# A change to a kernel

A Trainium2 kernel in raw Bass. Each change is traced through the code before it is run; then its result is given, and at the end why.

## The inputs

From the reference program:

~~~python
D_MODEL = 1024
BATCH = 1
SEQ = 512
DEPTH = 2
RMS_EPS = 1e-6
ROPE_THETA = 500000.0
HEAD_DIM = 64
ROPE_DIMS = HEAD_DIM // 4
Q_BLOCK = 128
NEG_INF = -1e30
MLSTM_HEADS = 4
MLSTM_HEAD_DIM = D_MODEL // 2 // MLSTM_HEADS
MLSTM_W = MLSTM_HEADS * MLSTM_HEAD_DIM
MLSTM_CHUNK = 64
CONV_WIDTH = 4
DIFF_HEADS = 4
DIFF_HEAD_DIM = D_MODEL // 2 // DIFF_HEADS // 2
DIFF_W = DIFF_HEADS * 2 * DIFF_HEAD_DIM
NSA_HEADS = D_MODEL // HEAD_DIM
NSA_KV_HEADS = 4
NSA_HEAD_DIM = HEAD_DIM
NSA_Q_W = NSA_HEADS * NSA_HEAD_DIM
NSA_KV_W = NSA_KV_HEADS * NSA_HEAD_DIM
CMP_BLOCK = 32
CMP_STRIDE = 16
CMP_HIDDEN = 256
SEL_BLOCK = 64
N_SEL = 6
N_LOCAL = 2
WINDOW = 256
NSA_Q_BLOCK = 32
FORCE_SCORE = 1e4
FFN_HIDDEN = -(-8 * D_MODEL // (3 * 256)) * 256
EVEN_SPLITS = (2 * MLSTM_W, MLSTM_W, MLSTM_W, MLSTM_HEADS, MLSTM_HEADS, DIFF_W, DIFF_W, DIFF_W)
ODD_SPLITS = (NSA_Q_W,) + (NSA_KV_W,) * 6 + (3 * NSA_HEADS,)
kernel_name = "hybrid_mlstm_diffattn_nsa_swiglu"
~~~

The reference program's inputs, by name, type and shape:

~~~text
x: float32 [1, 512, 1024]
l0_mix_norm: float32 [1024]
l0_w_in: float32 [1024, 3592]
l0_conv_w: float32 [4, 1024]
l0_b_igate: float32 [4]
l0_b_fgate: float32 [4]
l0_mlstm_norm: float32 [4, 128]
l0_lam_q1: float32 [64]
l0_lam_k1: float32 [64]
l0_lam_q2: float32 [64]
l0_lam_k2: float32 [64]
l0_diff_norm: float32 [4, 128]
l0_w_out: float32 [1024, 1024]
l0_ffn_norm: float32 [1024]
l0_w_gate: float32 [1024, 2816]
l0_w_up: float32 [1024, 2816]
l0_w_down: float32 [2816, 1024]
l1_mix_norm: float32 [1024]
l1_w_in: float32 [1024, 2608]
l1_cmp_pos_k: float32 [32, 64]
l1_cmp_w1_k: float32 [2048, 256]
l1_cmp_w2_k: float32 [256, 64]
l1_cmp_pos_v: float32 [32, 64]
l1_cmp_w1_v: float32 [2048, 256]
l1_cmp_w2_v: float32 [256, 64]
l1_b_gate: float32 [16, 3]
l1_w_out: float32 [1024, 1024]
l1_ffn_norm: float32 [1024]
l1_w_gate: float32 [1024, 2816]
l1_w_up: float32 [1024, 2816]
l1_w_down: float32 [2816, 1024]
final_norm: float32 [1024]
~~~

## The kernel

This version passes the check below. Parts that the changes do not touch are left out, as marked.

~~~python
from contextlib import ExitStack
import concourse.bass as bass
from concourse import mybir
ALU = mybir.AluOpType
ACT = mybir.ActivationFunctionType
AX = mybir.AxisListType
F32 = mybir.dt.float32
F32R = mybir.dt.float32r
P = 128
D = 1024
T = 512
KT = D // P
TT = T // P
# ... lines 14 to 18 left out
GROUPS, HEADS, HD = 4, 16, 64
NSEL = 6
NCMP, CPAD = 31, 32
# ... lines 22 to 29 left out
C_CONV, C_MLN, C_DFN, C_POSK, C_POSV, PROWS = 40, 72, 76, 80, 96, 112
GAIN = [0, 8, 16, 24, 32]
K_IDENT, K_ONES, K_ROPEC, K_ROPES, K_CAUSAL, K_WIN = 0, 128, 256, 768, 1280, 1792
K_CADD, K_VIS, K_TRI, K_SEL, K_KLT, K_SA, K_SB, K_HALF, K_END = 2176, 2304, 2336, 2464, 2976, 3040, 3048, 3056, 3088
# ... lines 34 to 47 left out
    col = np.arange(P)
# ... lines 49 to 76 left out
UNIT_LIST = (L0_UNITS + run("WO0", 8) + run("UP0", 2 * HT) + run("DN0", 16) + L1_UNITS
             + run("WO1", 8) + run("UP1", 2 * HT) + run("DN1", 16))
UNITS = len(UNIT_LIST)
AT = {unit: u for u, unit in enumerate(UNIT_LIST)}
FIRST = {name: AT[name, 0] for name, _ in UNIT_LIST}
# ... lines 82 to 104 left out
    bank, used, nxt, turn = {}, [0] * 8, 0, 0
# ... lines 106 to 108 left out
        elif kind in ("UP0", "UP1"):
# ... lines 110 to 118 left out
        elif kind in ("QD", "KD", "QK", "O"):
# ... lines 120 to 128 left out
        bank[kind, k] = (b, used[b])
# ... lines 130 to 173 left out
    before = ROUNDS[k - 1]
# ... lines 175 to 193 left out
TAKE_OF = {first + k: t for t, (first, count) in enumerate(TAKES) for k in range(count)}
def takes_in(k):
    return [t for t, (first, _) in enumerate(TAKES) if first in sets_in(k)]
# ... lines 197 to 203 left out
TURN_AT = {turn: p for p, turn in enumerate(TURNS)}
# ... lines 205 to 207 left out
def gain_at(n, m, it=0):
    c = GAIN[n] + m
    return slice(c, c + 1) if isinstance(it, int) else bass.ds(it * 2 + c, 1)
def tile_at(m, it=0, step=2):
    return slice(m * T, (m + 1) * T) if isinstance(it, int) else bass.ds(it * (step * T) + m * T, T)
def trunk(nc, A, consts, out):
    with ExitStack() as ctx:
        at = [(nc.sbuf_base + 31) // 32 * 32]
        def place(name, width, dt=F32, offset=None):
            o = at[0] if offset is None else offset
            if offset is None:
                at[0] += (4 * width + 31) // 32 * 32
            return nc.alloc_sbuf_tensor_at(name, [P, width], dt, offset=o)[:, :]
        sems = {}
        def S(name):
            if name not in sems:
                sems[name] = ctx.enter_context(nc.semaphore(name))
            return sems[name]
        kc = place("shape_constants", K_END)
        par = place("feature_params", PROWS)
        hT = place("residual", KT * T)
        y_at = at[0]
        yh = place("y_high", KT * T, F32R)
        yl = place("y_low", KT * T, F32R)
        rinv = place("rinv", T)
        raw = [place(f"raw{s}", UNIT) for s in range(RAW)]
        wh = [place(f"w_high{s}", UNIT, F32R) for s in range(SPL)]
        wl = [place(f"w_low{s}", UNIT, F32R) for s in range(SPL)]
        tmp = [place(f"work{s}", 516) for s in range(4)]
        rcol = place("rcol", 4)
        msq = place("msq", 4)
        ssx = place("ssx", 4)
        bif = place("bias_if", 2)
        bgate = place("bias_gate", 48)
        lams = place("lam_sums", 2)
        lame = place("lam_exps", 2)
        neglam = place("neg_lambda", 4)
        w2k = place("w2k", 256)
        w2v = place("w2v", 128)
        ucol = place("u_col", 16)
        densq = place("den_sq", 4)
        em2col = place("exp_neg2m_col", 16)
        hss = place("head_sumsq", 32)
        hrc = place("head_rms", 32)
        gates = place("gates", 192)
# ... lines 253 to 260 stand in the diff
        def row(name, first, rows, dt=F32):
            return place(name, rows * T, dt, arena + 4 * first * T)
        qk = row("qk_m", 0, 8)
        vm = place("v_m", 4 * VMW, F32, arena + 4 * 8 * T)
        so = row("sig_o", 13, 4)
        qd = row("q_d", 17, 4)
        kd = row("k_d", 21, 4)
        vd = row("v_d", 25, 4)
        sn = [row(f"step{s}", 29 + s, 1) for s in range(8)]
        decay = [row("decay0", 13, 3), row("decay1", 29, 3), row("decay2", 25, 4)]
        nmb = row("neg_m_rows", 37, 4)
        pT = [row(f"diff_probs_T{s}", 41 + s, 1) for s in range(2)]
        osb = [place(f"head_rows{s}", P, F32, arena + 4 * (43 * T + s * P)) for s in range(2)]
        osq = place("head_squares", P, F32, arena + 4 * (43 * T + 2 * P))
# ... lines 275 to 285 left out
        qraw = row("q_raw", 0, 8)
        gpre = row("gate_pre", 31, 1)[0:48, :]
# ... lines 288 to 297 left out
        sr = [row(f"score{s}", r, 1) for s, r in enumerate((6, 41, 7, 40, 36, 37, 38, 39))]
        eT = [place(f"probs_T{s}", 8 * T, F32, y_at + 4 * 8 * T * s) for s in range(2)]
        osum = [row(f"branch_sums{s}", 42 + s, 1) for s in range(2)]
        vcb = row("vc_blocks", 42, 2)
        vhid = [row(f"v_hidden{s}", 28 + s, 1) for s in range(2)]
        cT = [row(f"cmp_probs_T{i}", 36 + i, 1) for i in range(TT)]
        hrow = row("hidden_rows", 30, 1)
        hg = place("h_gained", KT * T, F32, y_at)
        oh, ol = row("o_high", 8, 8, F32R), row("o_low", 16, 8, F32R)
        orow = place("out_rows", KT * T, F32, y_at + 4 * KT * T)
        abank = [ctx.enter_context(nc.psum_tensor(f"acc{b}", [P, T], F32)) for b in range(ABANKS)]
        aux = ctx.enter_context(nc.psum_tensor("aux", [P, 4, T], F32))
        ident = kc[:, K_IDENT:K_IDENT + P]
        ones = kc[:, K_ONES:K_ONES + P]
        ropec, ropes = kc[:, K_ROPEC:K_ROPEC + T], kc[:, K_ROPES:K_ROPES + T]
# ... lines 313 to 336 left out
        w1 = {"C1K": rows("l1_cmp_w1_k"), "C1V": rows("l1_cmp_w1_v")}
        def ps(tile):
            b = BANK[tile][0]
            return abank[b] if b < ABANKS else aux[:, b - ABANKS, :]
        def col(m, n=P):
            return slice(m * n, (m + 1) * n)
        def tcol(m):
            return slice(m * T, (m + 1) * T)
        def bank_free(tile):
            return S(f"bank_free{BANK[tile][0]}")
        def wait_bank(eng, tile, it=0, per=0):
            n = BANK[tile][1]
            if n:
                eng.wait_ge(bank_free(tile), n + it * per)
        def wait_taken(eng, tile, it=0, per=0):
            eng.wait_ge(bank_free(tile), BANK[tile][1] + 1 + it * per)
# ... lines 353 to 362 left out
        def split_high(act, u, it=0, per=0):
# ... lines 364 to 380 left out
            act.activation(dst, src, ACT.Copy).then_inc(S("split_high"), 1)
# ... lines 382 to 409 left out
        def take_probs(eng, t):
# ... lines 411 to 418 left out
            if on_act(t):
                eng.activation(dst, src, ACT.Copy).then_inc(S("probs_by_act"), 1)
# ... lines 421 to 426 left out
        def _(sp):
            sp.dma_start(kc[:, 0:256], consts[:, 0:256]).then_inc(S("ident_in"), 16)
# ... lines 429 to 473 left out
            sp.dma_start(kc[:, 256:K_END], consts[:, 256:K_END]).then_inc(S("consts_in"), 16)
# ... lines 475 to 484 left out
            sp.wait_ge(S("out_done"), 16 * TT)
        @block.tensor
        def _(pe):
# ... lines 488 to 508 left out
            def token_unit(u, tiles, j, fresh=False, behind=None):
                s = u % SPL
                unit_split(u)
                for i, tile in enumerate(tiles):
                    if j == 0:
                        wait_bank(pe, tile)
                    for kk in range(2):
                        k = 2 * j + kk
                        if fresh and i == 0:
                            pe.wait_ge(S("y_low"), k + 1)
                        y = slice(k * T + i * P, k * T + (i + 1) * P)
                        mm = mm3(ps(tile)[:, :], yh[:, y], yl[:, y], wh[s][:, tcol(kk)], wl[s][:, tcol(kk)],
                                 k == 0, k == KT - 1)
                    if i == TT - 1:
                        mm.then_inc(S("unit_done"), 1)
                    elif u == AT["VSW", 3]:
                        mm.then_inc(S("rows_done"), 1)
                    if behind:
                        behind(i)
# ... lines 528 to 601 left out
            pe.transpose(aux[:, 1, 0:8], prow[0:8, 0:P], ident[0:8, 0:8]).then_inc(S("gain_turned"), 1)
# ... lines 603 to 625 left out
            def scores(n):
                m, h, i = step(n)
                if m == 0:
                    if i == 0:
                        pe.wait_ge(S("rope_done"), 3 * (2 * h + 2))
# ... lines 631 to 680 left out
            def head_turn(n):
# ... lines 682 to 684 left out
                pe.transpose(TR, osb[n % 2], ident).then_inc(S("o_turned"), 1)
# ... lines 686 to 731 left out
            def ffn(layer):
# ... lines 733 to 744 left out
                def down_unit(c, it):
                    u, tile, half = u0 + c, (dn, c // 2), c % 2
# ... lines 747 to 749 left out
                    pe.wait_ge(S("ffn_low"), HT * layer + (HT - 6 if half == 0 else HT))
# ... lines 751 to 767 left out
            def last_tile(u0):
# ... lines 769 to 798 left out
                for i in range(TT):
# ... lines 800 to 816 left out
            u = FIRST["KC"]
# ... lines 818 to 821 left out
            for m in range(2):
                feature_unit(FIRST["VC"] + m, ("VC", m))
            def hidden_unit(name, j):
                u = AT[name, j]
                unit_split(u)
                if name == "C1V" and j == 0:
                    pe.wait_ge(S("hidden_taken"), 1)
                for cc in range(4):
                    c = 4 * j + cc
                    pe.wait_ge(S("cmp_low"), CHUNKS * (name == "C1V") + c + 1)
# ... lines 832 to 836 left out
            def hidden_turn(name):
                v = name == "C1V"
                pe.wait_ge(S("hidden_taken"), 1 + v)
                for hc in range(2):
                    mm = pe.transpose(aux[:, 3, hc * P:hc * P + CCOLS],
                                      hrow[0:CCOLS, 256 * v + hc * P:256 * v + (hc + 1) * P], ident[0:CCOLS, 0:CCOLS])
                mm.then_inc(S("hidden_turned"), 1)
# ... lines 844 to 852 left out
            hidden_turn("C1K")
            feature_unit(AT["Q", 4], ("Q", 4))
            pe.wait_ge(S("hidden_in"), 1)
            pe.wait_ge(S("pads"), 1)
            pe.wait_ge(S("small_in"), 13 * 16)
            wait_bank(pe, ("KCD", 0))
            for hc in range(2):
                mm = pe.matmul(ps(("KCD", 0))[:, 0:P], w2k[:, col(hc)], hid[:, col(hc)],
                               start=(hc == 0), stop=(hc == 1))
            mm.then_inc(S("kc_product"), 1)
            for j in range(3):
# ... lines 864 to 887 stand in the diff
            def cmp_sum(i):
                pe.wait_ge(S("c_probsT"), i + 1)
                if i == 0:
                    pe.wait_ge(S("vcb"), 1)
                for g in range(GROUPS):
                    tile = ("OC", 2 * i + g // 2)
                    if g % 2 == 0:
                        wait_bank(pe, tile)
                    mm = pe.matmul(ps(tile)[:, col(g % 2, 256)], cT[i][:, col(g)], vcb[:, col(g, 256)],
                                   start=True, stop=True)
                    if g % 2:
                        mm.then_inc(S("c_sum"), 1)
            def set_scores(n):
                i, win, h = set_of(n)
                keys = set_keys(i, win)
                a = slice(64 * (h % 2), 64 * (h % 2) + 64)
                if n >= 4:
                    pe.wait_ge(S("s_max"), maxima_before(n))
                elif n >= 2:
                    for k in range(4):
                        wait_taken(pe, ("VSW", k))
                else:
                    pe.wait_ge(S("c_masked"), TT)
# ... lines 911 to 942 stand in the diff
                    pe.wait_ge(S("c_probsT"), TT)
                elif p == 2:
                    wait_taken(pe, ("OC", 7))
                else:
                    kind, k = TURNS[p - 3]
                    if kind == "probs":
                        wait_probs(pe, k)
                    else:
                        pe.wait_ge(S("sums_taken"), k + 1)
            def take_turn(t):
                first, count = TAKES[t]
                wait_turn_bank(("probs", t))
                for n in range(first, first + count):
                    pe.wait_ge(S("s_exp"), n + 1)
                    c, probs = turn_column(n), probs_at(n)
                    for s in range(batch_tiles(n // 8)):
                        mm = pe.transpose(turn_bank(("probs", t))[:, c + s * P:c + (s + 1) * P], probs[:, col(s)], ident)
                    mm.then_inc(S("s_turned"), 1)
            def set_values(b, s):
# ... lines 962 to 968 left out
                for g in range(2):
                    v = (keys.start // P + s) * T + 256 * win + (h // 4 + g) * HD
                    mm = pe.matmul(ps(("OB", b))[64 * g:64 * g + 64, :].rearrange("p (h q) -> p h q", q=P),
                                   vsw[:, v:v + HD], probs[:, 4 * g:4 * g + 4, col(s)],
# ... lines 973 to 975 left out
            def sums_turn(b):
                wait_taken(pe, ("OB", b))
                wait_turn_bank(("sums", b))
                for a in range(4):
                    mm = pe.transpose(turn_bank(("sums", b))[:, col(a)], osum[b % 2][:, col(a)], ident)
                mm.then_inc(S("sums_turned"), 1)
            def rows_turn(q):
                i, half = TT - 1 - q // 2, q % 2
                pe.wait_ge(S("o_added"), 8 if i >= 2 else 12 if i == 1 else 15 + half)
# ... lines 985 to 988 left out
                for m in range(4):
                    f = i * D + (4 * half + m) * P
                    mm = pe.transpose(SCORE[q % 4][:, col(m)], oacc[:, f:f + P], ident)
                mm.then_inc(S("rows_turned"), 1)
            cmp_sum(0)
            set_scores(2)
            set_scores(3)
            cmp_sum(1)
            cmp_sum(2)
            for k in range(1, END_ROUND):
                for n in sets_in(k):
                    if n == 6:
                        cmp_sum(3)
                    set_scores(n)
# ... lines 1003 to 1014 left out
            u = FIRST["WO1"]
            unit_split(u)
            wait_bank(pe, ("WO1", 0))
            for first, end in ((P, T), (0, P)):
                pe.wait_ge(S("mix_low"), MIXED + (6 if first else 8))
                for k in range(KT):
                    f = slice(k * T + first, k * T + end)
# ... lines 1022 to 1034 left out
        def _(act):
            def norm_y(n, m, it=0):
                act.activation(yh[:, tile_at(m, it)], hT[:, tile_at(m, it)], ACT.Copy,
                               scale=par[:, gain_at(n, m, it)]).then_inc(S("y_high"), 1)
# ... lines 1039 to 1042 left out
            def norm_rows(n):
                act.wait_ge(S("norm_rows"), n + 1)
                act.activation(rinv, aux[:, 1, :], ACT.Copy).then_inc(S("rinv"), 1)
            def taken_scaled(dst, tile, i):
                act.activation(dst, ps(tile)[:, :], ACT.Copy, scale=rcol[:, i:i + 1]).then_inc(bank_free(tile), 1)
# ... lines 1048 to 1058 left out
            def rows_taken(i):
                b = 2 * i + 1
                act.wait_ge(S("x_turned"), b + 1)
                act.activation(hT.rearrange("p (m t) -> p m t", t=T)[:, 4:8, col(i)],
                               ps(("X", b))[:, :].rearrange("p (m t) -> p m t", t=P), ACT.Copy)\
                   .then_inc(bank_free(("X", b)), 1)
            def first_y(i):
                wait_taken(act, ("X", 2 * i))
                for m in range(2):
                    f = slice(m * T + i * P, m * T + (i + 1) * P)
                    act.activation(yh[:, f], hT[:, f], ACT.Copy, scale=par[:, gain_at(0, m)])\
                       .then_inc(S("y_tile_high" if i < TT - 1 else "y_high"), 1)
            rows_taken(0)
            act.wait_ge(S("raw_in0"), 16)
            act.activation(wh[0][:, 0:T], raw[0][:, 0:T], ACT.Copy).then_inc(S("first_high"), 1)
            act.activation(wh[0][:, T:2 * T], raw[0][:, T:2 * T], ACT.Copy).then_inc(S("split_high"), 1)
# ... lines 1075 to 1088 left out
            for i in range(TT):
# ... lines 1090 to 1096 left out
            def post(u):
                name, j = stage_of(u)
                if name in ("VM", "VD") and j == 3:
                    wait_unit(act, u)
                    for i in (0, 2):
                        act.activation(v_dst(name, i), ps((name, i))[:, :].rearrange("p (h n) -> p h n", n=P), ACT.Copy,
                                       scale=rcol[:, i:i + 1]).then_inc(bank_free((name, i)), 1)
                    if name == "VM":
                        act.wait_ge(S("negM_rows"), 4)
                        act.activation(nmb[:, tcol(3)], aux[:, 0, :], ACT.Copy).then_inc(S("negM_taken"), 1)
                elif name == "IF":
# ... lines 1108 to 1110 left out
                    act.activation(grow[0:4, 0:T], grow[0:4, 0:T], ACT.Exp, scale=-1.0).then_inc(S("f_soft"), 1)
# ... lines 1112 to 1116 left out
                elif name == "VM" and j == 2:
                    act.wait_ge(S("u_col"), 1)
                    act.activation(em2col, aux[:, 0, 16:32], ACT.Exp, scale=2.0).then_inc(S("exp_negm"), 1)
                    for h in range(3):
                        act.wait_ge(S("negM_rows"), h + 1)
                        act.activation(nmb[:, tcol(h)], aux[:, 1 + h, :], ACT.Copy).then_inc(S("negM_taken"), 1)
# ... lines 1123 to 1125 left out
                    norm_y(n, j)
                    if j == 7:
                        split_high(act, u + SPL)
                    square(n, j)
                elif name == "KC" and j == 0:
                    norm_rows(2)
                elif name in ("Q", "KS", "KW", "VC"):
                    if (name, j) == ("Q", 3):
                        act.wait_ge(S("hidden_turned"), 1)
                        act.activation(hid.rearrange("p (k g n) -> p k g n", k=2, n=CPAD)[:, :, :, 0:NCMP],
                                       aux[:, 3, 0:256].rearrange("p (k m) -> p k m", m=P)[:, :, 0:CCOLS]
# ... lines 1137 to 1143 stand in the diff
                        duplicate_keys(DUP_AT.index((name, j)))
                elif name in ("C1K", "C1V") and j == 3:
                    wait_unit(act, u)
                    act.activation(hrow[0:CCOLS, col(name == "C1V", 256)], aux[0:CCOLS, 2, 0:256], ACT.Silu)\
                       .then_inc(S("hidden_taken"), 1)
                    if name == "C1V":
                        cmp_exp(1)
                elif name == "GT":
                    cmp_exp(0)
                elif name == "VSW":
                    if j == 0:
                        act.wait_ge(S("hidden_turned"), 2)
                        act.wait_ge(S("v_hidden_zero"), 2)
                        for hc in range(2):
                            turned = aux[:, 3, hc * P:hc * P + CCOLS].rearrange("p (g n) -> p g n", n=NCMP)
                            act.activation(vhid[hc].rearrange("p (g h n) -> p g h n", h=4, n=CPAD)[:, :, :, 0:NCMP],
                                           turned.unsqueeze(2).to_broadcast([P, GROUPS, 4, NCMP]), ACT.Copy)\
                               .then_inc(S("hidden_in"), 1)
                    if j == 1:
                        act.wait_ge(S("gates_added"), 1)
# ... lines 1164 to 1171 left out
            def duplicate_keys(k):
                r = 8 + k
                act.wait_ge(S("rope_done"), 3 * r + 3)
                dst = ksd if k < 2 else kwd
                for g in range(2):
                    for half in range(2):
                        o = act.activation(dst[64 * half:64 * half + 64, tcol(2 * (k % 2) + g)],
                                           tmp[r % 2][64 * g:64 * g + 64, 0:T], ACT.Copy)
                o.then_inc(S("dup_done"), 1)
            def cmp_exp(i):
                act.wait_ge(S("c_shifted"), i + 1)
                act.activation(tmp[i % 2][:, 0:T], tmp[i % 2][:, 0:T], ACT.Exp, scale=HD ** -0.5)\
                   .then_inc(S("c_exp"), 1)
            def cmp_take(i):
                act.wait_ge(S("c_turned"), i + 1)
                act.activation(cT[i], aux[:, 2, :], ACT.Copy).then_inc(S("c_probsT"), 1)
# ... lines 1188 to 1197 left out
            def ffn_post(layer, t, c, it=0):
# ... lines 1199 to 1203 left out
                else:
                    act.wait_ge(S("ffn_prod"), n + 1 + it * per)
                    act.wait_ge(S("par_ready"), 1)
                    act.activation(Gh[:, tile_at(t, it, 2)], tmp[2 * (t % 2) + 1][:, 0:T], ACT.Copy)\
                       .then_inc(S("ffn_high"), 1)
            def down_post(layer, m, it=0):
# ... lines 1210 to 1214 left out
                else:
                    act.activation(hg[:, tile_at(m, it)], hT[:, tile_at(m, it)], ACT.Copy,
                                   scale=par[:, gain_at(n, m, it)]).then_inc(S("gained"), 1)
                square(n, m, it)
            def ffn(layer):
                u0, n = FIRST[f"UP{layer}"], 1 + 2 * layer
# ... lines 1221 to 1255 left out
            def take_probs_T(n):
# ... lines 1257 to 1260 left out
                act.activation(pT[n % 2][:, 0:w], aux[:, 3, 0:w], ACT.Copy).then_inc(S("d_probsT"), 1)
# ... lines 1262 to 1292 left out
            for s in range(SLOTS):
# ... lines 1294 to 1298 left out
                if name == "QK":
# ... lines 1300 to 1303 left out
                    act.activation(tmp[2 + q % 2][:, 0:T], tmp[q % 2][:, 3:3 + T], ACT.Copy,
                                   scale=par[:, C_CONV + 24 + j:C_CONV + 25 + j]).then_inc(S("conv_first"), 1)
# ... lines 1306 to 1334 left out
            def rows_high(q):
                i, half = TT - 1 - q // 2, q % 2
# ... lines 1337 to 1340 left out
            def take_sums(b):
# ... lines 1342 to 1344 left out
                act.activation(osum[b % 2], ps(("OB", b))[:, :], ACT.Copy).then_inc(bank_free(("OB", b)), 1)
# ... lines 1346 to 1352 left out
            for k in range(END_ROUND + 1):
# ... lines 1354 to 1358 left out
                behind = (0, 1) if len(sets) == 4 else (1, 3)
# ... lines 1360 to 1374 left out
            for h in range(2):
# ... lines 1376 to 1384 left out
                for i in (2 * h, 2 * h + 1):
                    act.wait_ge(S("fin_high"), i + 1)
                    act.activation(orow[:, i * D + T:i * D + 2 * T], FIN[i][1][:, :], ACT.Copy,
                                   scale=rcol[:, i:i + 1]).then_inc(S("out_high"), 1)
        @block.vector
        def _(dve):
# ... lines 1391 to 1396 left out
            def mean_square(n):
                if n == 0:
                    dve.wait_ge(S("x_sq"), TT)
# ... lines 1400 to 1403 left out
                dve.tensor_scalar(msq, src, 1.0 / D, EPS, ALU.mult, ALU.add).then_inc(S("msq"), 1)
            def norm_diag(n):
                dve.wait_ge(S("rcol"), n + 1)
                dve.tensor_tensor(tmp[3][:, 0:T].rearrange("p (i t) -> p i t", t=P),
                                  ident.unsqueeze(1).to_broadcast([P, TT, P]),
                                  rcol.unsqueeze(2).to_broadcast([P, TT, P]), ALU.mult).then_inc(S("norm_diag"), 1)
            def take(dst, tile, it=0, per=0, lo=0, hi=P, cols=slice(0, T)):
                return dve.tensor_tensor(dst, ps(tile)[lo:hi, cols], rinv[lo:hi, cols], ALU.mult)
            def rows_taken(i):
                b = 2 * i
                dve.wait_ge(S("x_turned"), b + 1)
                dve.tensor_copy(hT.rearrange("p (m t) -> p m t", t=T)[:, 0:4, col(i)],
                                ps(("X", b))[:, :].rearrange("p (m t) -> p m t", t=P)).then_inc(bank_free(("X", b)), 1)
            def first_low(i, m):
# ... lines 1418 to 1422 left out
                dve.scalar_tensor_tensor(out=yl[:, f], in0=hT[:, f], scalar=par[:, gain_at(0, m)],
                                         in1=yh[:, f].bitcast(F32), op0=ALU.mult, op1=ALU.subtract)\
                   .then_inc(S("y_tile_low" if i < TT - 1 else "y_low"), 1)
            def first_weights(half):
                dve.wait_ge(S("split_high" if half else "first_high"), 1)
                c = tcol(half)
                dve.tensor_tensor(wl[0][:, c], raw[0][:, c], wh[0][:, c].bitcast(F32), ALU.subtract)\
                   .then_inc(S("split_low" if half else "first_low"), 1)
            dve.memset(tmp[3][:, 0:256], 1.0).then_inc(S("warm_in"), 1)
            dve.memset(hid, 0.0).then_inc(S("pads"), 1)
# ... lines 1433 to 1451 left out
            dve.tensor_copy(par[:, 8:PROWS], ps(("PAR", 0))[:, 8:PROWS]).then_inc(bank_free(("PAR", 0)), 1)
# ... lines 1453 to 1464 left out
            def lam_sums():
                for k in range(2):
                    a = lamv[:, 128 * k:128 * k + 64]
                    dve.tensor_tensor_reduce(a, a, lamv[:, 128 * k + 64:128 * k + 128], 1.0, 0.0, ALU.mult, ALU.add,
                                             lams[:, k:k + 1]).then_inc(S("lam_sums"), 1)
            def lam_full():
                dve.wait_ge(S("lam_exps"), 1)
                dve.tensor_scalar(neglam[:, 0:1], lame[:, 1:2], lame[:, 0:1], -LAM_INIT, ALU.subtract, ALU.add)\
# ... lines 1473 to 1475 left out
            def rope_steps(r, src, dst, entries):
                s, a, b = S("rope_done"), tmp[r % 2][:, 0:T], tmp[2 + r % 2][:, 0:T]
# ... lines 1478 to 1487 left out
                dve.tensor_tensor(dst, a, b, ALU.add).then_inc(s, 1)
                for e in entries[2:]:
                    cmp_low(e)
            def rope_first_key():
                s, a, b = S("rope_done"), tmp[1][:, 0:T], tmp[3][:, 0:T]
# ... lines 1493 to 1497 left out
                dve.tensor_tensor(kd[:, 0:T], a, b, ALU.add).then_inc(s, 1)
            def post(u):
# ... lines 1500 to 1502 left out
                elif name == "IF":
                    wait_unit(dve, u)
                    dve.wait_ge(S("small_in"), 13 * 16)
                    dve.tensor_tensor(gsum, ps(("IF", 0))[0:64, :], rinv[0:64, :], ALU.mult)
                    dve.tensor_tensor(godd, ps(("IF", 0))[64:128, :], rinv[64:128, :], ALU.mult)\
                       .then_inc(bank_free(("IF", 0)), 1)
                    wait_taken(dve, ("IF", 0))
                    dve.scalar_tensor_tensor(out=fpre, in0=gsum[32:36, :], scalar=bif[32:36, 1:2], in1=godd[32:36, :],
                                             op0=ALU.add, op1=ALU.add).then_inc(S("f_pre"), 1)
                    dve.tensor_tensor(ipre, gsum[0:4, :], godd[0:4, :], ALU.add).then_inc(S("i_pre"), 1)
                elif name == "VM" and j == 1:
                    lam_sums()
                elif name == "VM" and j == 2:
                    dve.wait_ge(S("gate_cols"), 1)
                    dve.tensor_copy(ucol, aux[:, 0, 0:16]).then_inc(S("u_col"), 1)
                    lam_full()
                elif name in ("VM", "VD") and j == 3:
                    wait_unit(dve, u)
                    for i in (1, 3):
                        dve.tensor_scalar(v_dst(name, i), ps((name, i))[:, :].rearrange("p (h n) -> p h n", n=P),
                                          rcol[:, i:i + 1], None, ALU.mult).then_inc(bank_free((name, i)), 1)
# ... lines 1524 to 1538 stand in the diff
                        dve.wait_ge(S("vc_zero"), 1)
                        for h in range(4):
                            a = slice(32 * h, 32 * h + 32)
# ... lines 1542 to 1547 stand in the diff
                    dve.wait_ge(S("rope_done"), 3 * r)
                    if r >= 10:
                        dve.wait_ge(S("dup_done"), r - 9)
                    take(tmp[r % 2][:, 0:T], (name, j)).then_inc(bank_free((name, j)), 1)
                    wait_taken(dve, (name, j))
                    rope_steps(r, tmp[r % 2][:, 0:T], tmp[r % 2][:, 0:T], cmp_entries((name, j)))
                elif name == "Q":
                    wait_unit(dve, u)
                    r = 12 + j
                    take(qraw[:, tcol(j)], ("Q", j)).then_inc(bank_free(("Q", j)), 1)
                    wait_taken(dve, ("Q", j))
                    dve.wait_ge(S("rope_done"), 3 * r)
                    if j < 2:
                        dve.wait_ge(S("dup_done"), 3 + j)
                    rope_steps(r, qraw[:, tcol(j)], qrot[:, tcol(j)], cmp_entries((name, j)))
                    if j == 2:
                        for hc in range(2):
                            dve.memset(vhid[hc], 0.0).then_inc(S("v_hidden_zero"), 1)
                elif name in ("KC", "VC"):
# ... lines 1567 to 1572 left out
                    for g in range(2):
                        rows_ = slice(64 * g, 64 * g + 64)
                        for half in range(2):
                            o = dve.tensor_tensor(dst[64 * half:64 * half + 64,
                                                      (2 * j + g) * T:(2 * j + g + 1) * T - half],
                                                  ps((name, j))[rows_, half:T], rinv[rows_, half:T], ALU.mult)
                    o.then_inc(bank_free((name, j)), 1)
                    for e in cmp_entries((name, j)):
                        cmp_low(e)
                elif name == "GT":
                    wait_unit(dve, u)
                    take(gpre, ("GT", 0), hi=48).then_inc(bank_free(("GT", 0)), 1)
                    dve.wait_ge(S("rope_done"), 57)
                    cmp_shift(0)
# ... lines 1587 to 1595 stand in the diff
                       .then_inc(bank_free((name, j)), 1)
                    norm_low(1 + 2 * int(name[2]), j)
                    if j == 7:
                        split_low(dve, u + SPL)
            def token_take(u, dst):
                name, _ = stage_of(u)
                dve.wait_ge(S("rows_done"), 2)
                for i in (1, 3):
                    if i == 3:
                        wait_unit(dve, u)
                    dve.tensor_scalar(dst[:, tcol(i)], ps((name, i))[:, :], rcol[:, i:i + 1], None, ALU.mult)\
                       .then_inc(bank_free((name, i)), 1)
            def cmp_shift(i):
                x3 = tmp[i % 2][:, 0:T].rearrange("p (h n) -> p h n", n=CPAD)
# ... lines 1610 to 1619 stand in the diff
                dve.tensor_tensor(x3, x3, nmx.unsqueeze(2).to_broadcast([P, 16, CPAD]), ALU.subtract)\
                   .then_inc(S("c_shifted"), 1)
            def cmp_probs(i):
                x3 = tmp[i % 2][:, 0:T].rearrange("p (h n) -> p h n", n=CPAD)
                dve.wait_ge(S("c_exp"), i + 1)
                dve.tensor_reduce(rsum, x3, AX.X, ALU.add).then_inc(S("c_rsum"), 1)
                dve.wait_ge(S("c_rsum"), i + 1)
                dve.reciprocal(coef, rsum).then_inc(S("c_coef"), 1)
                if i == 0:
                    dve.tensor_tensor(x3, x3, kc[:, K_VIS:K_VIS + CPAD].unsqueeze(1).to_broadcast([P, 16, CPAD]),
                                      ALU.mult).then_inc(S("c_cut"), 1)
                    dve.wait_ge(S("c_cut"), 1)
                dve.wait_ge(S("c_coef"), i + 1)
                dve.tensor_tensor(x3, x3, coef.unsqueeze(2).to_broadcast([P, 16, CPAD]), ALU.mult)\
                   .then_inc(S("c_probs"), 1)
            def cmp_low(e):
                v, c = e // CHUNKS, e % CHUNKS
                k = slice(c * CCOLS, (c + 1) * CCOLS)
                dve.wait_ge(S("cmp_high"), e + 1)
                dve.scalar_tensor_tensor(out=kpl[:, k].rearrange("p (g n) -> p g n", n=NCMP), in0=cmp_view(v, c),
                                         scalar=par[:, C_POSK + e:C_POSK + e + 1],
                                         in1=kph[:, k].bitcast(F32).rearrange("p (g n) -> p g n", n=NCMP),
                                         op0=ALU.add, op1=ALU.subtract).then_inc(S("cmp_low"), 1)
            def gate_rows():
# ... lines 1644 to 1650 left out
                dve.tensor_tensor_scan(g[2], g[7], g[1], 0.0, ALU.mult, ALU.add).then_inc(s, 1)
                dve.wait_ge(s, 3)
                dve.wait_ge(S("i_pre"), 1)
                dve.scalar_tensor_tensor(out=g[3], in0=ipre, scalar=bif[0:4, 0:1], in1=g[2],
                                         op0=ALU.add, op1=ALU.subtract).then_inc(s, 1)
# ... lines 1656 to 1661 left out
            def ffn_post(layer, t, c, it=0):
                n = HT * layer + t
                tile = (f"UP{layer}", 2 * t + c)
                wait_unit(dve, FIRST[f"UP{layer}"] + 2 * t + c, it, 4)
                if c == 0:
                    if t >= 2:
                        dve.wait_ge(S("ffn_prod"), n - 1 + it * 2)
                    take(tmp[2 * (t % 2)][:, 0:T], tile).then_inc(bank_free(tile), 1)
                    if t >= 1:
                        ffn_low(layer, t - 1, it)
                else:
                    take(tmp[2 * (t % 2) + 1][:, 0:T], tile).then_inc(bank_free(tile), 1)
# ... lines 1674 to 1677 left out
            def down_post(layer, m, it=0):
                wait_unit(dve, FIRST[f"DN{layer}"] + 2 * m + 1, it, 4)
                tile = (f"DN{layer}", m)
                dve.tensor_tensor(hT[:, tile_at(m, it, 2)], ps(tile)[:, :], hT[:, tile_at(m, it, 2)], ALU.add)\
                   .then_inc(bank_free(tile), 1)
                if layer == 0:
                    norm_low(2, m, it)
            def ffn(layer):
                u0, n = FIRST[f"UP{layer}"], 1 + 2 * layer
# ... lines 1687 to 1714 left out
            def head_mean(n):
                m, h, i = step(n)
                dve.wait_ge(S("o_sq"), n + 1)
                if m == 0:
                    r0 = rsum[:, 2 * (n % 8):2 * (n % 8) + 1]
                    dve.scalar_tensor_tensor(out=hss[:, n:n + 1], in0=r0, scalar=r0, in1=hss[:, n:n + 1],
                                             op0=ALU.mult, op1=ALU.add).then_inc(S("o_mean"), 1)
                else:
# ... lines 1723 to 1728 left out
                    dve.tensor_tensor(hss[:, n:n + 1], hss[:, n:n + 1], d2, ALU.add).then_inc(S("o_mean"), 1)
# ... lines 1730 to 1739 left out
            def diff_mix(n):
# ... lines 1741 to 1749 left out
                dve.scalar_tensor_tensor(out=a, in0=b, scalar=coef[:, c + 1:c + 2], in1=a,
                                         op0=ALU.mult, op1=ALU.add).then_inc(S("d_mix"), 1)
# ... lines 1752 to 1790 left out
            for s in range(SLOTS):
# ... lines 1792 to 1797 left out
                if name in ("QD", "KD"):
                    if s >= 2:
                        dve.wait_ge(S("rope_done"), 3 * (s - 1))
                    take(tmp[s % 2][:, 0:T], (name, j)).then_inc(bank_free((name, j)), 1)
# ... lines 1802 to 1805 left out
                elif name == "QK":
                    q = s - 8
                    if q < 2:
                        dve.wait_ge(S("rope_done"), 21 + 3 * q)
                        dve.memset(tmp[q][:, 0:3], 0.0).then_inc(S("cin_pad"), 1)
                    take(tmp[q % 2][:, 3:3 + T], (name, j)).then_inc(bank_free((name, j)), 1)
                else:
                    take(so[:, tcol(j)], (name, j)).then_inc(bank_free((name, j)), 1)
# ... lines 1814 to 1816 left out
                if name == "QK":
# ... lines 1818 to 1821 left out
                    for k in (2, 1, 0):
                        if k < 2:
                            dve.wait_ge(S("conv"), 3 * q + 2 - k)
                        dve.scalar_tensor_tensor(out=acc, in0=tmp[q % 2][:, k:k + T],
                                                 scalar=par[:, C_CONV + 8 * k + j:C_CONV + 8 * k + j + 1], in1=acc,
                                                 op0=ALU.mult, op1=ALU.add).then_inc(S("conv"), 1)
# ... lines 1828 to 1853 left out
            def select_step(k):
# ... lines 1855 to 1860 left out
                other = s3.unsqueeze(2).to_broadcast([P, 4, 8, 8])
# ... lines 1862 to 1868 left out
                elif k == 1:
                    dve.tensor_reduce(imp, j4[:, :, 0:3], AX.X, ALU.add).then_inc(s, 1)
# ... lines 1871 to 1873 left out
                elif k == 3:
                    dve.scalar_tensor_tensor(out=i8, in0=ph.rearrange("p (g j r) -> p g j r", j=8, r=4)[:, :, 0:7, 3],
                                             scalar=0.5, in1=i8, op0=ALU.mult, op1=ALU.add).then_inc(s, 1)
# ... lines 1877 to 1893 left out
                elif k == 9:
                    dve.tensor_tensor(gt, gt, eq, ALU.add).then_inc(s, 1)
                elif k == 10:
                    dve.tensor_reduce(rank, gt.rearrange("p (b k) -> p b k", k=8), AX.X, ALU.add).then_inc(s, 1)
                else:
                    dve.tensor_scalar(selb, rank, NSEL - 0.5, -BIG, ALU.is_ge, ALU.mult).then_inc(s, 1)
            def cmp_out(i):
                dve.wait_ge(S("gates"), 1)
                for half in range(2):
                    tile = ("OC", 2 * i + half)
                    dve.wait_ge(S("c_sum"), 2 * i + half + 1)
                    g = gate_of(i, half, 0)
                    dve.tensor_tensor(oacc[:, i * D + half * T:i * D + (half + 1) * T].rearrange("p (h d) -> p h d", d=HD),
                                      ps(tile)[:, :].rearrange("p (h d) -> p h d", d=HD),
                                      g.unsqueeze(2).to_broadcast([P, 8, HD]), ALU.mult).then_inc(bank_free(tile), 1)
            def set_max(n):
# ... lines 1910 to 1922 left out
                dve.tensor_tensor_reduce(probs_at(n), scores_at(n), mask, -(HD ** -0.5), BIG,
                                         ALU.add, ALU.min, nmx[:, n % 16:n % 16 + 1]).then_inc(S("s_max"), 1)
# ... lines 1925 to 1945 left out
            def rows_low(q):
                i, half = TT - 1 - q // 2, q % 2
# ... lines 1948 to 1952 left out
            for k in range(END_ROUND + 1):
# ... lines 1954 to 1959 left out
                behind = (2, 3) if len(sets) == 4 else (4, 7)
# ... lines 1961 to 1982 left out
            for h in range(2):
                tokens = slice(256 * h, 256 * h + 256)
                dve.wait_ge(S("half_done"), h + 1)
                dve.tensor_tensor(hT[:, 7 * T + 256 * h:7 * T + 256 * h + 256], ps(("DN1", 7 - h))[:, tokens],
                                  hT[:, 7 * T + 256 * h:7 * T + 256 * h + 256], ALU.add).then_inc(S("half_added"), 1)
                dve.wait_ge(S("half_cols"), h + 1)
                dve.tensor_scalar(msq[:, 2 * h:2 * h + 2],
                                  aux[:, 0, 4 * h:4 * h + 4].rearrange("p (i w) -> p i w", w=2)[:, :, 0],
                                  1.0 / D, EPS, ALU.mult, ALU.add).then_inc(S("msq"), 1)
# ... lines 1992 to 1997 left out
        def _(pool):
# ... lines 1999 to 2002 left out
            pool.dma_start(bif[0:4, 0:1], A["l0_b_igate"].unsqueeze(1)).then_inc(S("small_in"), 16)
            pool.dma_start(bif[32:36, 1:2], A["l0_b_fgate"].unsqueeze(1)).then_inc(S("small_in"), 16)
# ... lines 2005 to 2008 left out
            for hc in range(2):
                for dup in range(2):
                    pool.dma_start(w2k[:, hc * P + dup * HD:hc * P + (dup + 1) * HD],
                                  A["l1_cmp_w2_k"][hc * P:(hc + 1) * P, :]).then_inc(S("small_in"), 16)
# ... lines 2013 to 2017 left out
            def rope(r, src, dst):
# ... lines 2019 to 2024 left out
                pool.tensor_tensor(dst, a, b, ALU.add).then_inc(s, 1)
# ... lines 2026 to 2113 left out
            for b in range(NSETS // 8):
# ... lines 2115 to 2121 left out
                pool.tensor_tensor(o, o, tmp[b % 2][:, 0:T], ALU.add).then_inc(S("o_added"), 1)
# ... lines 2123 to 2126 left out
            for h in range(2):
                half = slice(2 * h, 2 * h + 2)
                pool.wait_ge(S("msq"), 4 + h + 1)
                pool.tensor_tensor(rcol[:, half], msq[:, half], neghalf[:, half], ALU.pow).then_inc(S("out_scale"), 1)
# ... lines 2131 to 2152 left out
~~~

## The check

Each version is built for the chip and then run in the instruction-level simulator with its race detector on. The run must end, and the outputs must be finite and agree with the reference within bounds. A version can fail by a data race, a semaphore race, a deadlock, NaN or inf, wrong values, a read of memory that it has not written, or a refusal by the build. The simulator fills memory that was never written with NaN and refuses most reads of bytes that still belong to an earlier tile.

## Change 1, to the kernel above

~~~diff
--- before.py
+++ after.py
@@ -253,8 +253,8 @@
         nmx = place("neg_max", 16)
         rsum = place("row_sum", 16)
         coef = place("coef", 16)
-        kcd = place("kc_dup", 128)
         hid = place("cmp_hidden", 256)
+        kcd = hid
         neghalf = place("neg_half", 32)
         arena = (at[0] + 127) // 128 * 128
         assert arena + 4 * 2 * HT * T <= nc.sbuf_usable_end, (arena + 4 * 2 * HT * T, nc.sbuf_usable_end)
@@ -864,24 +864,22 @@
                 hidden_unit("C1V", j)
                 feature_unit(AT["Q", 5 + j], ("Q", 5 + j))
             narrow_unit(FIRST["GT"], ("GT", 0), 48)
-            def cmp_scores(i):
+            def cmp_scores(i, pairs=range(HEADS // 2)):
                 if i == 0:
                     wait_taken(pe, ("KCD", 0))
                     wait_taken(pe, ("Q", 7))
-                else:
-                    pe.wait_ge(S("c_masked"), i)
-                for h in range(HEADS):
-                    a = slice(64 * (h % 2), 64 * (h % 2) + 64)
-                    q = slice((h // 2) * T + i * P, (h // 2) * T + (i + 1) * P)
-                    mm = pe.matmul(aux[:, h % 2, (h // 2) * CPAD:(h // 2 + 1) * CPAD], qraw[a, q],
-                                   kcd[a, (h // 4) * CPAD:(h // 4 + 1) * CPAD], start=True, stop=True)
-                mm.then_inc(S("c_scores"), 1)
+                if i >= 2:
+                    pe.wait_ge(S("c_masked"), i - 1)
+                for m in pairs:
+                    q = slice(m * T + i * P, m * T + (i + 1) * P)
+                    mm = pe.matmul(aux[:, i % 2, col(m, 2 * CPAD)], qraw[:, q], kcd[:, col(m // 2, 2 * CPAD)],
+                                   start=True, stop=True)
+                if pairs.stop == HEADS // 2:
+                    mm.then_inc(S("c_scores"), 1)
             def cmp_turn(i):
                 pe.wait_ge(S("c_probs"), i + 1)
                 if i >= 1:
                     pe.wait_ge(S("c_probsT"), i)
-                else:
-                    pe.wait_ge(S("gates_added"), 1)
                 for g in range(GROUPS):
                     mm = pe.transpose(aux[:, 2, col(g)], tmp[i % 2][:, col(g)], ident)
                 mm.then_inc(S("c_turned"), 1)
@@ -911,32 +909,54 @@
                 k = (kwd if win else ksd)[a, (h // 4) * T + keys.start:(h // 4) * T + keys.stop]
                 q = slice((h // 2) * T + i * P, (h // 2) * T + (i + 1) * P)
                 pe.matmul(scores_at(n), qrot[a, q], k, start=True, stop=True).then_inc(S("s_scores"), 1)
+            def hidden_and_gates_turn():
+                wait_taken(pe, ("GT", 0))
+                for i in range(TT):
+                    mm = pe.transpose(aux[:, 3, 256 + 48 * i:304 + 48 * i], gpre[:, col(i)], ident[0:48, 0:48])
+                mm.then_inc(S("gates_turned"), 1)
+                hidden_turn("C1V")
+            def compressed_values(groups):
+                if groups.start == 0:
+                    pe.wait_ge(S("hidden_in"), 3)
+                    pe.wait_ge(S("gates_added"), 1)
+                for g in groups:
+                    for hc in range(2):
+                        mm = pe.matmul(aux[:, 3, col(g, HD)], vhid[hc][:, col(g)], w2v[:, col(hc, HD)],
+                                       start=(hc == 0), stop=(hc == 1))
+                if groups.stop == GROUPS:
+                    mm.then_inc(S("vc_product"), 1)
+            def first_set_scores():
+                pe.wait_ge(S("dup_done"), 4)
+                pe.wait_ge(S("rope_done"), 60)
+                set_scores(0)
+                set_scores(1)
+            def behind_values0(i):
+                if i == 2:
+                    hidden_and_gates_turn()
+                elif i == 3:
+                    cmp_turn(0)
+            def behind_values1(i):
+                if i < 2:
+                    cmp_scores(2, range(4 * i, 4 * i + 4))
+                else:
+                    compressed_values(range(2 * i - 4, 2 * i - 2))
+            def behind_values2(i):
+                if i == 0:
+                    cmp_turn(1)
+                elif i < 3:
+                    cmp_scores(3, range(4 * i - 4, 4 * i))
+            def behind_values3(i):
+                if i == 0:
+                    cmp_turn(2)
+                elif i == 1:
+                    first_set_scores()
+                elif i == 3:
+                    cmp_turn(3)
             cmp_scores(0)
             hidden_unit("C1V", 3)
             cmp_scores(1)
-            for j in range(4):
-                token_unit(FIRST["VSW"] + j, [("VSW", i) for i in range(4)], j)
-                if j == 0:
-                    hidden_turn("C1V")
-                    wait_taken(pe, ("GT", 0))
-                    for i in range(TT):
-                        mm = pe.transpose(aux[:, 2, 48 * i:48 * i + 48], gpre[:, col(i)], ident[0:48, 0:48])
-                    mm.then_inc(S("gates_turned"), 1)
-                    cmp_scores(2)
-                elif j == 1:
-                    pe.wait_ge(S("hidden_in"), 3)
-                    for g in range(GROUPS):
-                        for hc in range(2):
-                            mm = pe.matmul(aux[:, 3, col(g, HD)], vhid[hc][:, col(g)], w2v[:, col(hc, HD)],
-                                           start=(hc == 0), stop=(hc == 1))
-                    mm.then_inc(S("vc_product"), 1)
-                    cmp_scores(3)
-                cmp_turn(j)
-                if j == 2:
-                    pe.wait_ge(S("dup_done"), 4)
-                    pe.wait_ge(S("rope_done"), 60)
-                    set_scores(0)
-                    set_scores(1)
+            for j, behind in enumerate((behind_values0, behind_values1, behind_values2, behind_values3)):
+                token_unit(FIRST["VSW"] + j, [("VSW", i) for i in range(4)], j, behind=behind)
             def wait_turn_bank(turn):
                 p = TURN_AT[turn]
                 if p < 2:
@@ -1137,7 +1157,14 @@
                                        .rearrange("p k (g n) -> p k g n", n=NCMP), ACT.Copy).then_inc(S("hidden_in"), 1)
                     if (name, j) == ("Q", 4):
                         act.wait_ge(S("kc_product"), 1)
-                        act.activation(kcd, ps(("KCD", 0))[:, 0:P], ACT.Copy).then_inc(bank_free(("KCD", 0)), 1)
+                        kc_pairs = kcd.rearrange("p (g n) -> p g n", n=2 * CPAD)
+                        for a in range(2):
+                            half, other = slice(64 * a, 64 * a + 64), slice(64 - 64 * a, 128 - 64 * a)
+                            act.activation(kc_pairs[other, :, col(a, CPAD)],
+                                           kc[other, 0:P].rearrange("p (g n) -> p g n", n=CPAD), ACT.Copy, scale=0.0)
+                            o = act.activation(kc_pairs[half, :, col(a, CPAD)],
+                                               ps(("KCD", 0))[half, 0:P].rearrange("p (g n) -> p g n", n=CPAD), ACT.Copy)
+                        o.then_inc(bank_free(("KCD", 0)), 1)
                     for e in cmp_entries((name, j)):
                         cmp_high(e)
                     if (name, j) in DUP_AT:
@@ -1524,15 +1551,16 @@
                 elif name == "VSW":
                     if j == 0:
                         dve.wait_ge(S("gates_turned"), 1)
+                        dve.wait_ge(S("hidden_turned"), 2)
                         dve.tensor_tensor(gates.rearrange("p (i n) -> p i n", n=48),
-                                          aux[:, 2, 0:192].rearrange("p (i n) -> p i n", n=48),
+                                          aux[:, 3, 256:448].rearrange("p (i n) -> p i n", n=48),
                                           bgate.unsqueeze(1).to_broadcast([P, TT, 48]), ALU.add)\
                            .then_inc(S("gates_added"), 1)
                     if j == 3:
                         token_take(u, vsw)
                     else:
-                        if j < 2:
-                            cmp_shift(j + 2)
+                        if j == 0:
+                            cmp_shift(2)
                         cmp_probs(j + 1)
                     if j == 1:
                         dve.wait_ge(S("vc_product"), 1)
@@ -1542,6 +1570,7 @@
                             o = dve.tensor_copy(vcb[a, :].rearrange("p (g n) -> p g n", n=256)[:, :, col(h, HD)],
                                                 aux[a, 3, 0:256].rearrange("p (g n) -> p g n", n=HD))
                         o.then_inc(S("vcb"), 1)
+                        cmp_shift(3)
                 elif name in ("KS", "KW"):
                     wait_unit(dve, u)
                     r = {"KS": 8, "KW": 10}[name] + j
@@ -1587,9 +1616,9 @@
                 elif name == "C1V" and j == 3:
                     wait_unit(dve, u)
                     dve.memset(vcb, 0.0).then_inc(S("vc_zero"), 1)
+                    cmp_probs(0)
                     dve.wait_ge(S("rope_done"), 60)
                     cmp_shift(1)
-                    cmp_probs(0)
                 elif name in ("WO0", "WO1"):
                     wait_unit(dve, u)
                     dve.tensor_tensor(hT[:, tcol(j)], ps((name, j))[:, :], hT[:, tcol(j)], ALU.add)\
@@ -1610,10 +1639,9 @@
                 dve.wait_ge(S("c_scores"), i + 1)
                 if i >= 2:
                     dve.wait_ge(S("c_turned"), i - 1)
-                dve.tensor_tensor(tmp[i % 2][:, 0:T].rearrange("p (k a n) -> p a k n", a=2, n=CPAD),
-                                  aux[:, 0:2, 0:256].rearrange("p a (k n) -> p a k n", n=CPAD),
-                                  kc[:, K_CADD + i * CPAD:K_CADD + (i + 1) * CPAD].unsqueeze(1).unsqueeze(1)
-                                  .to_broadcast([P, 2, 8, CPAD]), ALU.add).then_inc(S("c_masked"), 1)
+                dve.tensor_tensor(x3, aux[:, i % 2, :].rearrange("p (h n) -> p h n", n=CPAD),
+                                  kc[:, K_CADD + i * CPAD:K_CADD + (i + 1) * CPAD].unsqueeze(1)
+                                  .to_broadcast([P, 16, CPAD]), ALU.add).then_inc(S("c_masked"), 1)
                 dve.wait_ge(S("c_masked"), i + 1)
                 dve.tensor_reduce(nmx, x3, AX.X, ALU.max).then_inc(S("c_max"), 1)
                 dve.wait_ge(S("c_max"), i + 1)
~~~

### Trace

1. The diff in order, without judgement.
- `kcd = hid`: the 128-column buffer goes, and `kcd` becomes the 256-column `hid`.
- `cmp_scores`: eight K=128 matmuls of 64 columns into bank `aux[:, i % 2]`; waits `c_masked >= i-1` from i=2; takes a `pairs` range.
- `cmp_turn`: the `gates_added` wait goes.
- New PE helpers: the gates turn goes to `aux[:, 3, 256:448]`, and values, scores and turns run as `behind(i)` inside the VSW units.
- ACT at ("Q", 4): four copies build a block-diagonal `kcd`.
- DVE: gates come from bank 3 after `hidden_turned >= 2`; `cmp_shift(3)` follows `vcb`; `cmp_probs(0)` precedes `cmp_shift(1)`; the mask reads one bank.

2. Is `hid` dead when `kcd` is written? PE reads `hid[:, col(hc)]` in the KCD product, then increments `kc_product`, and ACT waits for it. C1V uses `vhid`. The next PE reader does `wait_taken(pe, ("KCD", 0))`. Closed.

3. Is every byte of `kcd` defined? With a=0, partitions 64..127 get columns 0..31 of each 64-block as `kc * 0.0`, and partitions 0..63 get the product. With a=1, the halves swap and columns 32..63 are filled. That covers all 256 columns on all 128 partitions. `kc[:, 0:128]` is the identity, so the zeros are finite. PE transposes already consumed it before the `x_turned` that ACT waited on. The increment is on the last ACT copy; the Trainium skill ("TensorE: Matmul & The Clock Gate") gives ACT a strict FIFO queue. Closed.

4. Are the scores right? For m=3, `qraw[:, 3*T+i*P ...]` holds heads 6 and 7, and `kcd[:, 64:128]` is group 1, as 6//4 = 7//4 = 1. Output columns 192..255 are heads 6 and 7, 32 each. `x3` is "(h n)" with n=32, so head h sits at 32h. Eight pairs fill 512 columns, one bank. Each matmul is complete in itself with `start=True`. Closed.

5. Are banks 0 and 1 reused safely? i=0 writes bank 0, and i=1 writes bank 1, which the old `cmp_scores(0)` also wrote behind the same KCD and Q7 waits; between them stands only C1V unit 3, in bank 2. i=2 waits `c_masked >= 1`, the read of bank 0. i=3 waits `>= 2`, the read of bank 1. `set_scores(0)` waits `c_masked >= 4`. The split calls are ranges 0..3 and 4..7; only stop 8 increments `c_scores`. Closed.

6. Can `cmp_turn(0)` overwrite bank 2 early without its `gates_added` wait? Gates no longer live there. The Silu read of bank 2 ends in `hidden_taken` 2, which `hidden_turn("C1V")` waits on at i=2, ahead of i=3. Closed.

7. Is there a cycle?
- VSW0 i=3 needs `c_probs` 1: DVE `cmp_probs(0)` needs `c_exp` 1, ACT at GT needs `c_shifted` 1, and DVE at GT needs `c_scores` 1, issued before C1V unit 3. Met.
- DVE at VSW0: `cmp_shift(2)` needs `c_turned` 1 (VSW0 i=3) and `c_scores` 3 (VSW1 i=1). VSW1 must be split by then. Splits are queued as `u + SPL`, and the two-slot pattern implies that they come ahead; the loop itself is left out.
- DVE at VSW1: `vc_product` comes at VSW1 i=3, needing `hidden_in` 3 and `gates_added` 1. Then `cmp_shift(3)` needs `c_turned` 2 (VSW2 i=0) and `c_scores` 4 (VSW2 i=2).
- VSW3 i=0 needs `c_probs` 3; i=3 needs `c_probs` 4 after `c_exp` 4. ACT's placement of `cmp_exp(2)` and `cmp_exp(3)` is left out.
No cycle appears in the printed lines.

8. Bank 3, writes first. PE turns the gates into columns 256..447, then `hidden_turn("C1V")` writes columns 0..251. DVE waits `gates_turned` 1 and `hidden_turned` 2, so no PE write overlaps its read. `compressed_values(range(0, 2))` waits `hidden_in` 3 and `gates_added` 1, so both reads end before PE writes again. PE against the readers is closed.

9. Bank 3, the two readers. Are they ordered against each other?
- ACT at VSW j=0: `act.wait_ge(S("hidden_turned"), 2)`, `act.wait_ge(S("v_hidden_zero"), 2)`, then two copies from `aux[:, 3, hc * P:...]` on all 128 partitions.
- DVE at VSW j=0: `gates_turned` 1, `hidden_turned` 2, then `aux[:, 3, 256:448]` on all 128 partitions.

`v_hidden_zero` was raised at ("Q", 2), long before. ACT's only printed wait on `gates_added` is at j == 1. DVE does not wait for `hidden_in`. ACT's earlier `cmp_exp(1)` needs `c_shifted` 2, which precedes the DVE gates read. No path leads from the end of either read to the start of the other; the same increment, `hidden_turned` 2, releases both. In the old code DVE read gates in bank 2 while ACT read hidden rows in bank 3, so the move created this pair.

10. Does a read beside a read count, with disjoint columns? The Trainium skill ("PSUM — Partial Sum Buffer") says that ScalarE and VectorE on one bank and 32-partition quadrant at once raise `PSUM_COLLISION`, reads against reads and disjoint columns included. The kernel has a matching habit at ("VM", 2): DVE copies `aux[:, 0, 0:16]` and raises `u_col`, and ACT waits for it before reading `aux[:, 0, 16:32]`, though `em2col` does not need `ucol`. Whether the detector reports read with read is not settled by the printed code.

11. Remaining places. `cmp_probs(0)` uses `tmp[0]`, `rsum` and `coef`, while `cmp_shift(1)` uses `tmp[1]` and waits `rope_done` 60 first. `cmp_shift(3)` rewrites `tmp[1]` after `c_turned` 2. Value groups 0..1 then 2..3 each finish their hc pair before the next start. `vcb` is copied after `vc_product`. All closed.

12. Weighing. Layout, aliasing and semaphore counts hold, and no cycle shows. The one open fault is step 9: ACT and DVE read PSUM bank 3 on the same quadrants, released by one event, with nothing between them. The expected failure is a PSUM bank conflict, reported as a data race; the doubt is whether a pair of reads is flagged.

Verdict before the run: it fails with a data race (chance of passing: 39 in 100).

### Result

The version failed with a data race.

~~~text
PsumBankConflict: PSUM bank conflict (core 0): DVE READ(aux) and the earlier Activation READ(aux) both use PSUM bank 7, partitions 0-31, and nothing orders them: the earlier instruction is Activation instruction #462 and engine DVE is only synchronized with Activation instructions through #460.
Prior Instruction I-6108 : ACT Activation out=[dt.float32@v_hidden1_153_set:[[512, 128], [32, 16], [1, 31]]] in=[dt.float32@aux_set+1664:[[2048, 128], [31, 4], [0, 4], [1, 31]], 0, 1, 0] func=ActivationFunctionType.Copy  update:S[hidden_in]++1
Current Instruction I-8139 : DVE TensorTensor wait:S[hidden_turned]>=2 out=[dt.float32@gates_82_set:[[192, 128], [1, 192]]] in=[dt.float32@aux_set+1792:[[2048, 128], [1, 192]], dt.float32@bias_gate_71_set:[[48, 128], [0, 4], [1, 48]]] op=AluOpType.add  update:S[gates_added]++1
~~~

## Trying a fix

Step 9 found it: ACT's hidden-row copies (the message's #462) and DVE's `gates_added` instruction read bank 7, `aux[:, 3]`, both released by `hidden_turned` 2. DVE has to wait for `hidden_in` 3, which #462 supplies.

~~~diff
--- before.py
+++ after.py
@@ -1552,5 +1552,5 @@
                     if j == 0:
                         dve.wait_ge(S("gates_turned"), 1)
-                        dve.wait_ge(S("hidden_turned"), 2)
+                        dve.wait_ge(S("hidden_in"), 3)
                         dve.tensor_tensor(gates.rearrange("p (i n) -> p i n", n=48),
                                           aux[:, 3, 256:448].rearrange("p (i n) -> p i n", n=48),
~~~

`hidden_in` gets one increment at ("Q", 3) and two at VSW 0, so 3 means both ACT reads ended; they follow `hidden_turned` 2, so that order is kept. ACT's printed needs, `c_shifted` 2 and `v_hidden_zero` 2, precede this DVE wait, so no cycle appears. PE still waits for both readers. The remaining risk is a later fault the first one hid, or a left-out ACT wait ahead of the copies; passing is likely. Chance of passing: 84 in 100.

The patched version passed the check.

The pass confirms that waiting for `hidden_in` 3 puts DVE's read after ACT's two reads and that the added wait causes no deadlock; the patched version was not run on a chip. The patch cures the fault: the gate addition, and the DVE work queued behind it, now comes after the two copies. Another place would be ACT at VSW j=0: a wait for `gates_added` 1 before its copies, with DVE's `hidden_turned` wait kept; that was not run.

## Why change 1 failed

Two engines that use one PSUM bank and quadrant must be ordered, reads against reads included, even on disjoint columns: the PSUM page says so, and the check enforces it. The page reports `PSUM_COLLISION` and wrong data for such reads, measured on trn2, so an overlap could give wrong values on a chip. Before the change separate banks kept these reads apart, so no semaphore between them was needed.

The trace in hindsight. Steps 9 and 10 decided it, and both hold. The result settles step 10's doubt: the detector does report two reads. Step 7 rested partly on left-out lines and a guess, the split order ("the two-slot pattern implies that they come ahead") and the place of `cmp_exp(2)` and `cmp_exp(3)`. The patched version, which differs in one DVE wait, ran to its end, so no deadlock lies there. The trace named no second fault, and the run showed none.

To carry over. When a change moves a PSUM result into a bank that other engines use, check that any two engines' accesses to the same bank and 32-partition quadrant are ordered with each other, reads against reads included, even where their columns are disjoint. That two reads both follow the TensorE write does not order them.
